# A change to a kernel

A Trainium2 kernel in raw Bass. Each change is traced through the code before it is run; then its result is given, and at the end why.

## The inputs

From the reference program:

~~~python
D_MODEL = 1024
BATCH = 1
SEQ = 256
DEPTH = 2
HEAD_DIM = 64
N_Q_HEADS = 8
N_KV_HEADS = 2
GQA_GROUP = N_Q_HEADS // N_KV_HEADS
ATTN_WIDTH = N_Q_HEADS * HEAD_DIM
KV_WIDTH = N_KV_HEADS * HEAD_DIM
N_CONV_GROUPS = 8
CONV_WIDTH = N_CONV_GROUPS * HEAD_DIM
MIX_WIDTH = ATTN_WIDTH + CONV_WIDTH
CONV_K = 3
WINDOW = 128
BLOCK = 128
D_FF = 2816
NORM_EPS = 1e-6
Q_END = ATTN_WIDTH
K_END = Q_END + KV_WIDTH
V_END = K_END + KV_WIDTH
CB_END = V_END + CONV_WIDTH
CC_END = CB_END + CONV_WIDTH
CH_END = CC_END + CONV_WIDTH
IN_WIDTH = CH_END
DEPTH_2 = 1
N_META = 16
GRID_W = 64
EPS = 1e-6
MLA_HEADS = 8
MLA_NOPE = 128
MLA_ROPE = 64
MLA_V = 128
MLA_Q_RANK = 256
MLA_KV_RANK = 256
MLA_WIDTH = MLA_HEADS * MLA_V
ROPE_BASE = 10000.0
Q_BLOCK = 128
NA_HEADS = 16
NA_HEAD_DIM = 64
NA_WIDTH = NA_HEADS * NA_HEAD_DIM
NA_WIN_R = 8
NA_WIN_C = 16
D_INNER = MLA_WIDTH + NA_WIDTH
IN_SIZES = (MLA_Q_RANK, MLA_KV_RANK, MLA_ROPE, MLA_WIDTH, NA_WIDTH, NA_WIDTH, NA_WIDTH, NA_WIDTH)
def setup_inputs(seed=0):
    out = dict(first_inputs(seed))
    for name, value in second_inputs(seed + 1).items():
        if name != "x":
            out[name + "_2"] = value
    return out
def setup_inputs(seed=0):
    import zlib
    import numpy as np
    out = dict(_drawn_inputs(seed))
    spreads = {}
    factors = {'attn_sink': 4.513,
     'norm_w_2': 6.012,
     'q_lat_norm_w_2': 8.0,
     'kv_lat_norm_w_2': 8.0,
     'mla_qn_w_2': 8.0,
     'mla_qpe_w_2': 8.0,
     'mla_kn_w_2': 8.0,
     'mla_kpe_w_2': 8.0,
     'na_q_norm_w_2': 8.0,
     'na_k_norm_w_2': 8.0,
     'na_meta_bias_2': 3.65}
    for name, (base, spread) in spreads.items():
        noise = np.random.default_rng([zlib.crc32(name.encode()), seed]).standard_normal(out[name].shape)
        drawn = base * np.exp(spread * noise) if base else spread * noise
        out[name] = jnp.asarray(drawn.astype(out[name].dtype))
    for name, factor in factors.items():
        out[name] = (out[name] * factor).astype(out[name].dtype)
    return out
~~~

## The kernel

This version passes the check below. Parts that the changes do not touch are left out, as marked.

~~~python
from contextlib import ExitStack
import numpy as np
import concourse.bass as bass
from concourse import mybir
F32 = mybir.dt.float32
F32R = mybir.dt.float32r
ACT = mybir.ActivationFunctionType
ALU = mybir.AluOpType
AX_X = mybir.AxisListType.X
P = 128
D = 1024
KT = D // P
T = 256
META = 16
TM = T + META
LAYERS = 2
FF = 2816
FT = FF // P
EPS = 1e-6
MASKED = -1e30
HEADS, HD, BLK = 8, 64, 128
QT = HEADS * HD // P
CT = 4
MH, MN, MR = 8, 128, 64
NH = 16
GW, WR, WC = 64, 4, 16
RELR, RELC = 15, 31
SLOTS = 4
PRIME = 1
LEAD = SLOTS - 1
# ... lines 31 to 39 left out
        self.pieces, self.start, self.before, self.w8, self.cols = pieces, start, before, w8, cols
# ... lines 41 to 45 left out
    phases, before, w8 = {}, [0] * SLOTS, 0
# ... lines 47 to 51 left out
        before = [b + u for b, u in zip(before, slot_uses(pieces, start))]
# ... lines 53 to 56 left out
MLA_PIECES = 2 + 1 + 2 + 2 + 2 + 2 + 1 + 8
NA_PIECES = 24
FILL = 8 + 8
FILL0 = MLA_PIECES + NA_PIECES
SECOND = FILL0 + FILL + 8
def mla_outputs():
    outs, piece = [], 0
# ... lines 64 to 73 left out
    outs = [("naq", j, base + j) for j in range(8)]
# ... lines 75 to 78 left out
LAG = 1
NORM_WIDTH = {"kv": 256, "kpe": 64, "ql": 256, "kn": 128, "qn": 128, "qpe": 64, "naq": 64, "nak": 64}
TOKENS = {"kv": TM, "kpe": TM, "ql": T, "kn": TM, "qn": T, "qpe": T, "naq": T, "nak": TM, "gate": T}
G_NORM = 0
G_CONV = G_NORM + 8 * KT
G_SINK = G_CONV + LAYERS * CT * 3
G_HEAD = G_SINK + LAYERS * HEADS
HEAD_GAIN = {"kv": 0, "ql": 2, "kn": 4, "qn": 5, "kpe": 6, "qpe": 7, "naq": 8, "nak": 9}
SMALL = G_HEAD + 10
def build(nc, xT, metaT, w8, wd, small, mats, btab, rope, colmask, metabias, relbias, out):
    with ExitStack() as ctx:
        def sem(name):
            return ctx.enter_context(nc.semaphore(name))
        def sb(name, shape, dt=F32, stack=ctx):
            return stack.enter_context(nc.sbuf_tensor(name, shape, dt))
        x = sb("x_res", [P, KT, TM])
# ... lines 95 to 102 stand in the diff
        g32 = sb("gated_32", [P, 2, T])
# ... lines 104 to 113 stand in the diff
        rop = sb("rope_sb", [P, 2, TM])
        cmask = sb("colmask_sb", [P, GW])
        metab = sb("metabias_sb", [P, NH, META])
        mx = sb("row_max", [P, 2 * NH])
        nm = sb("neg_max", [P, 2 * NH])
        sums = sb("row_sums", [P, 2 * NH])
# ... lines 120 to 125 stand in the diff
            glo = sb("g_lo", [P, FT, T], F32R, first)
            bt = sb("btab_sb", [P, HEADS, 3 * BLK], F32, first)
            q32 = sb("q_32", [P, QT, T], F32, first)
            k32 = sb("k_32", [P, T], F32, first)
            v32 = sb("v_32", [P, 2, P], F32, first)
            cc32 = sb("conv_c", [P, T], F32, first)
            u = sb("conv_u", [P, T + 2], F32, first)
            ya = sb("conv_ya", [P, T], F32, first)
# ... lines 134 to 139 stand in the diff
            kn = sb("k_heads", [P, 8, TM], F32, second)
            qn = sb("q_heads", [P, 8, T], F32, second)
            qp = sb("q_rope", [P, MH // 2, T], F32, second)
# ... lines 143 to 150 stand in the diff
        raw_full = [sem(f"raw_full{s}") for s in range(SLOTS)]
        hi_ready = [sem(f"hi_ready{s}") for s in range(SLOTS)]
        lo_ready = [sem(f"lo_ready{s}") for s in range(SLOTS)]
        w_used = [sem(f"w_used{s}") for s in range(SLOTS)]
# ... lines 155 to 161 stand in the diff
        ln_done, rstd_done = sem("ln_done"), sem("rstd_done")
        h32_done, h_hi, h_lo = sem("h32_done"), sem("h_hi_done"), sem("h_lo_done")
        x_ready = [sem(f"x_ready{p}") for p in range(2)]
        gate_scaled = [sem(f"gate_scaled{p}") for p in range(2)]
        up_scaled = [sem(f"up_scaled{p}") for p in range(2)]
        silu_done = [sem(f"silu_done{p}") for p in range(2)]
        g_mul = [sem(f"g_mul{p}") for p in range(2)]
        g_hi = [sem(f"g_hi_done{p}") for p in range(2)]
        g_lo = [sem(f"g_lo_done{p}") for p in range(2)]
        qkv_done = sem("qkv_done")
        rs2_done = sem("rs2_done")
        vt_done, v_done = sem("vt_done"), sem("v_done")
        cc_done, u_done, y_step = sem("cc_done"), sem("u_done"), sem("y_step")
        m_done, mix_hi, mix_lo = sem("m_done"), sem("mix_hi"), sem("mix_lo")
        sc_done, s_add, mx_done, nm_done = sem("sc_done"), sem("s_add"), sem("mx_done"), sem("nm_done")
# ... lines 177 to 186 stand in the diff
        fill_taken = sem("fill_taken")
        y_done, y_hi, y_lo = sem("y_done"), sem("y_hi_done"), sem("y_lo_done")
        res_done, stored = sem("res_done"), sem("stored")
# ... lines 190 to 192 left out
            return layer * LAYER_USES[ph.slot(i)] + lap + (ph.uses(i) + PRIME)
        def uses0(n):
# ... lines 195 to 208 stand in the diff
            for s in raw_full:
                sp.sem_inc(s, 16 * PRIME)
            for p in range(2):
                half = slice(p * KT // 2, (p + 1) * KT // 2)
                sp.dma_start(x[:, half, 0:T], xT[:, half]).then_inc(x_loaded[p], 16)
            def load(src, cols, slot, count):
                sp.wait_ge(lo_ready[slot], count - 1)
                sp.dma_start(raw[:, slot, 0:cols], src).then_inc(raw_full[slot], 16)
# ... lines 217 to 242 left out
        @block.gpsimd
        def _(pool):
# ... lines 245 to 252 stand in the diff
                    if k == 0:
                        pool.tensor_copy(acc[:, 0:n], sq[:, 0, 0:n]).then_inc(acc_step, 1)
# ... lines 255 to 267 left out
            for l in range(LAYERS):
                add_squares(3 * l + 1)
                for jj in range(CT):
# ... lines 271 to 275 left out
                    for n, at in enumerate((ya, yb, yc)):
                        pool.tensor_scalar(at[:], u[:, 2 - n:T + 2 - n], tap[2 - n], None, ALU.mult).then_inc(y_step, 1)
                    pool.wait_ge(y_step, c * 6 + (3 + PRIME))
                    pool.tensor_tensor(yb[:], yb[:], yc[:], ALU.add).then_inc(y_step, 1)
                    pool.wait_ge(y_step, c * 6 + (4 + PRIME))
                    pool.tensor_tensor(ya[:], ya[:], yb[:], ALU.add).then_inc(y_step, 1)
                    pool.wait_ge(y_step, c * 6 + (5 + PRIME))
                    pool.tensor_tensor(ya[:], ya[:], rs[:, 0, 0:T], ALU.mult).then_inc(y_step, 1)
                add_squares(3 * l + 2)
# ... lines 285 to 301 stand in the diff
                act.sem_inc(s, PRIME)
            act.dma_start(sml[:], small).then_inc(g_loaded, 16)
            def split(slot, cols, count):
                act.wait_ge(raw_full[slot], count * 16)
                act.wait_ge(w_used[slot], count - 1)
                act.activation(whi[:, slot, 0:cols], raw[:, slot, 0:cols], ACT.Copy).then_inc(hi_ready[slot], 1)
# ... lines 308 to 449 left out
            def split2(piece):
                if piece < SECOND:
                    split(piece % SLOTS, PT8, uses2(piece))
            def gate_tanh(j, b):
                if 2 <= j < 8:
                    act.wait_ge(silu_all, j - 1)
                elif j >= 10:
                    act.wait_ge(fill_taken, j - 9)
# ... lines 458 to 464 stand in the diff
                    for piece in pieces[0:1]:
                        split2(piece + LEAD)
# ... lines 467 to 473 left out
                    if g is not None and outs[st["groups"][g][0]][0] in latw:
                        for i in st["groups"][g]:
# ... lines 476 to 479 left out
                            act.activation(yhi[:, off + k * wid:off + (k + 1) * wid], h32[:, c, 0:wid],
                                           ACT.Copy).then_inc(h_hi, 1)
                    i = n - LAG
                    g = st["done_at"].get(i)
                    if g is not None:
                        members = st["groups"][g]
                        kind = outs[members[0]][0]
                        m = st["normed"][members[-1]]
                        act.wait_ge(sq_used[m % 2], 3 * (m % 2) + m // 2 + 1)
# ... lines 489 to 531 stand in the diff
        def _(dve):
            for s in (*lo_ready, *gate_scaled, *up_scaled, *g_mul, *x_ready, s_add, o_done, cc_done, u_done, m_done):
# ... lines 534 to 637 left out
            def denominators(n, a, b, add_sink):
                dve.wait_ge(exp_done, n + 1)
                src = sums
                if add_sink:
                    dve.tensor_tensor(den[:, a:b], sums[:, a:b], es[:, a:b], ALU.add).then_inc(den_done, 1)
                    dve.wait_ge(den_done, n + 1)
                    src = den
                dve.reciprocal(rec[:, a:b], src[:, a:b]).then_inc(rec_done, 1)
# ... lines 646 to 726 left out
            for k in range(KT):
                dve.scalar_tensor_tensor(out=x[:, k, 0:T], in0=x[:, k, 0:T], scalar=sml[:, 6 * KT + k:6 * KT + k + 1],
# ... lines 729 to 735 stand in the diff
            def normed_dst(kind, k, c):
                if kind in latw:
                    return h32[:, c, 0:TOKENS[kind]]
                if kind in ("kpe", "qpe"):
                    return S[:, c % 2, 0:TOKENS[kind]]
                return {"kn": kn, "nak": kn, "qn": qn, "naq": qn}[kind][:, k, :]
            def silu(count, j, gate, taken):
# ... lines 743 to 759 stand in the diff
                    pieces = st["pieces"].get(n, [])
                    for piece in pieces[0:1]:
                        split2(piece + LEAD)
                    i = n - LAG - 2
                    if i in st["ropes"]:
                        c, nt = st["ropes"][i], TOKENS[outs[i][0]]
                        dst = kp[:] if outs[i][0] == "kpe" else qp[:, outs[i][1], :]
# ... lines 767 to 785 left out
                    if g is not None:
                        dve.wait_ge(rstd_done, 8 + g + 1)
                        for i in st["groups"][g]:
# ... lines 789 to 792 left out
                            gain = G_HEAD + HEAD_GAIN[kind] + (k if kind in latw else 0)
# ... lines 794 to 797 left out
                            ins.then_inc(pj_taken, 1)
                    i = n - LAG
                    if 0 <= i < len(outs):
# ... lines 801 to 885 stand in the diff
            for s in w_used:
                pe.sem_inc(s, PRIME)
            def product(o, slot, t, xh, xl, first, last, n=P):
                h, lo = whi[:, slot, t * P:(t + 1) * P], wlo[:, slot, t * P:(t + 1) * P]
                pe.matmul(o, h, xh, start=first, stop=False)
                pe.matmul(o, h, xl, start=False, stop=False)
                return pe.matmul(o, lo, xh, start=False, stop=last)
# ... lines 893 to 1012 left out
            def wout(l, q):
# ... lines 1014 to 1022 left out
                a.then_inc(w_used[s0], 1)
                b.then_inc(w_used[s1], 1)
                for o in range(2, KT):
                    slot = PHASES["wout"].slot(o)
                    pe.wait_ge(lo_ready[slot], uses("wout", o, l))
                    pe.wait_ge(x_ready[o % 2], q * 4 + (o // 2 + PRIME - 4))
                    for k in range(KT):
# ... lines 1030 to 1036 stand in the diff
                qkv(l, l * 3 + 1)
                conv(l)
# ... lines 1039 to 1046 left out
            def begin(piece):
                pe.wait_ge(lo_ready[piece % SLOTS], uses2(piece))
            def run(outs, n):
# ... lines 1050 to 1067 left out
                elif kind in ("kn", "qn", "qpe"):
# ... lines 1069 to 1073 left out
                    for i in range(2):
                        c = src + i * wid
                        mm = product(o[:, 0:TOKENS[kind]], slot, 2 * (k % 4) + i, yhi[:, c:c + wid],
                                     ylo[:, c:c + wid], i == 0, i == 1)
                elif kind == "uv":
                    tt = k % 3
                    if tt == 0:
# ... lines 1081 to 1089 stand in the diff
                        mm = pe.matmul(o[:], yhi[:, c:c + P], wl, start=False, stop=i == 1)
                else:
                    tt = k % 3
# ... lines 1093 to 1099 stand in the diff
                            pe.matmul(b[:], hlo[:, c:c + P], wh, start=False, stop=False)
                            mm = pe.matmul(b[:], hhi[:, c:c + P], wl, start=False, stop=kp_ == 3 and i == 1)
                        return mm
                    if tt == 0:
                        for kp_ in range(3):
                            begin(piece - 3 + kp_)
                            for tile in range(3):
                                mm = values(kp_, tile)
# ... lines 1108 to 1111 left out
            def sums_of(outs, st, n):
                g = st["done_at"].get(n)
                if g is not None:
# ... lines 1115 to 1118 left out
                    for a, i in enumerate(st["groups"][g]):
                        m = st["normed"][i]
                        sum_squares(m % 2, 32 + m // 2 + 1, a == 0, i == st["groups"][g][-1], TOKENS[kind],
# ... lines 1122 to 1134 stand in the diff
                        c, nt = st["ropes"][i], TOKENS[outs[i][0]]
                        pe.wait_ge(pj_taken, st["n0"] + i + 1)
                        if c >= 1:
# ... lines 1138 to 1207 stand in the diff
                    mm = product(o, slot, k, yhi[:, y], ylo[:, y], k == 0, k == KT - 1)
                mm.then_inc(w_used[slot], 1)
# ... lines 1210 to 1230 stand in the diff
                    mm = product(bank[o][:, 0:T], slot, k, yhi[:, y], ylo[:, y], k == 0, k == KT - 1)
                    if k == KT - 1:
                        mm.then_inc(w_used[slot], 1)
            for o in range(2, 8):
                piece = FILL0 + FILL + o
# ... lines 1236 to 1242 stand in the diff
    return n + 1 == len(outs) or outs[n + 1][2] != outs[n][2]
def mid_outputs(outs, n):
    before = 0 if outs is MLA else sum(not ends_piece(MLA, i) for i in range(len(MLA)))
# ... lines 1246 to 1249 left out
    for n, (kind, k, piece) in enumerate(outs):
        st["pieces"][n] = list(range(seen, piece + 1))
        seen = piece + 1
        if kind in NORM_WIDTH:
# ... lines 1254 to 1263 left out
MLA, NA = mla_outputs(), na_outputs()
ST_MLA = structure(MLA, 0, 0, 0, 0)
ST_NA = structure(NA, len(MLA), len(ST_MLA["groups"]), len(ST_MLA["normed"]), MLA_PIECES)
MLA_SCALE = float(np.float32((MN + MR) ** -0.5))
# ... lines 1268 to 1306 left out
    cut = np.cumsum([0, 256, 256, MR, D, D, D, D, D])
    qlat, kvlat, kpe, gmla, naq, nak, nav, gna = (w[:, cut[i]:cut[i + 1]] for i in range(8))
# ... lines 1309 to 1315 left out
    for n, (kind, _, _) in enumerate(MLA):
# ... lines 1317 to 1351 left out
    bias = a["na_rel_bias_2"][0].reshape(NH, -1)
    at = [((np.arange(6)[None, :, None] + 5 - half) * RELC + WC - 1 + c[None, None, :] - c[:, None, None])
          for half in range(2)]
    rel = bias[:, np.concatenate(at, 0)]
# ... lines 1356 to 1370 left out
~~~

## The check

Each version is built for the chip and then run in the instruction-level simulator with its race detector on. The run must end, and the outputs must be finite and agree with the reference within bounds. A version can fail by a data race, a semaphore race, a deadlock, NaN or inf, wrong values, a read of memory that it has not written, or a refusal by the build. The simulator fills memory that was never written with NaN and refuses most reads of bytes that still belong to an earlier tile.

## Change 1, to the kernel above

~~~diff
--- before.py
+++ after.py
@@ -95,8 +95,8 @@
         raw = sb("w_raw", [P, SLOTS, PTD])
         whi = sb("w_hi", [P, SLOTS, PTD], F32R)
         wlo = sb("w_lo", [P, SLOTS, PTD], F32R)
-        hhi = sb("h_hi", [P, KT * TM + P - META], F32R)
-        hlo = sb("h_lo", [P, KT * TM + P - META], F32R)
+        hhi = sb("h_hi", [P, KT * TM], F32R)
+        hlo = sb("h_lo", [P, KT * TM], F32R)
         sq = sb("squares", [P, 2, TM])
         h32 = sb("h_32", [P, 4, TM])
         sg = sb("silu_gate", [P, 2, T])
@@ -104,10 +104,11 @@
         lnv = sb("ln_mean", [P, 2, TM])
         acc = lnv[:, 1]
         rs = sb("rstd", [P, 2, TM])
-        S = sb("scores_sb", [P, 2, 3 * BLK])
-        Pr = sb("probs", [P, 2, 3 * BLK])
-        PT = sb("probs_T", [P, 2, 3 * BLK])
-        O32 = sb("attn_out", [P, 2, D])
+        s_all = sb("scores_sb", [P, 4 * TM])
+        pr_all = sb("probs", [P, 4 * TM])
+        PT = sb("probs_T", [P, 4, 3 * BLK])
+        S, Pr = (a[:, 0:6 * BLK].rearrange("p (s c) -> p s c", s=2) for a in (s_all, pr_all))
+        S4, Pr4 = (a[:].rearrange("p (s c) -> p s c", s=4) for a in (s_all, pr_all))
         sml = sb("small_sb", [P, SMALL])
         mat = sb("mats_sb", [P, 3, P])
         ones = sb("ones_sb", [P, P])
@@ -120,6 +121,7 @@
         es = sb("sink_terms", [P, 2 * HEADS])
         den = sb("denominators", [P, 2 * NH])
         rec = sb("reciprocals", [P, 2 * NH])
+        vmask = sb("meta_rows", [P, 1])
         ident, ones64, rot = mat[:, 0, :], mat[:, 1, :], mat[:, 2, :]
         with ExitStack() as first:
             ghi = sb("g_hi", [P, FT, T], F32R, first)
@@ -134,6 +136,7 @@
             yb = sb("conv_yb", [P, T], F32, first)
             yc = sb("conv_yc", [P, T], F32, first)
             m32 = sb("mix_32", [P, 2, T], F32, first)
+            O32 = sb("attn_out", [P, 2, D // 2], F32, first)
         with ExitStack() as second:
             yhi = sb("y_hi", [P, 16 * T], F32R, second)
             ylo = sb("y_lo", [P, 16 * T], F32R, second)
@@ -143,8 +146,9 @@
             V = sb("v_heads", [P, 3, D], F32, second)
             kp = sb("k_rope", [P, TM], F32, second)
             sgate = sb("silu_all", [P, 8, T], F32, second)
-            rel = sb("rel_bias", [P, 2, 6, GW], F32, second)
-        QL0 = 2 * TM + P - META
+            rel = sb("rel_bias", [P, 4, TM], F32, second)
+        QL0 = 2 * TM
+        KEYS = (0, BLK, TM - BLK)
         latw = {"kv": (0, TM), "ql": (QL0, T)}
         bank = [ctx.enter_context(nc.psum_tensor(f"bank{i}", [P, 512], F32)) for i in range(8)]
         SCORE, TRANS, OUT, SUM = 4, (5, 7), (6, 1), 7
@@ -155,7 +159,7 @@
         x_loaded = [sem(f"x_loaded{p}") for p in range(2)]
         g_loaded = sem("g_loaded")
         c_loaded, b_loaded = sem("c_loaded"), sem("b_loaded")
-        const_set, pad_set = sem("const_set"), sem("pad_set")
+        const_set, second_set = sem("const_set"), sem("second_set")
         sq_done = [sem(f"sq_done{p}") for p in range(2)]
         acc_step, sum_done = sem("acc_step"), sem("sum_done")
         sq_used = [sem(f"sq_used{p}") for p in range(2)]
@@ -177,10 +181,11 @@
         exp_done, den_done, rec_done = sem("exp_done"), sem("den_done"), sem("rec_done")
         tr_done, pt_done, pv_done, o_done = sem("tr_done"), sem("pt_done"), sem("pv_done"), sem("o_done")
         ot_done = sem("ot_done")
+        pn_done = sem("pn_done")
         fx_done = sem("fx_done")
         pj_done, pj_taken = sem("pj_done"), sem("pj_taken")
         rot_done, rt_done, rope_done = sem("rot_done"), sem("rt_done"), sem("rope_done")
-        rel_loaded = [sem(f"rel_loaded{p}") for p in range(2)]
+        rel_loaded = [sem(f"rel_loaded{p}") for p in range(4)]
         rel_ready = sem("rel_ready")
         silu_all = sem("silu_all_done")
         th_done = sem("th_done")
@@ -195,14 +200,20 @@
             return n + PRIME
         def uses2(i):
             return LAYERS * LAYER_USES[i % SLOTS] + i // SLOTS + (1 + PRIME)
-        def y32(y):
-            return (sg if y >= 8 and y // 2 % 2 else g32)[:, y % 2]
+        def unit(v0, step, hh):
+            return v0 + 2 * step + hh
+        U0 = LAYERS * HEADS
+        STEPS0 = LAYERS * HEADS
         def wait_output(eng, outs, n):
             piece = outs[n][2]
             if ends_piece(outs, n):
                 eng.wait_ge(w_used[piece % SLOTS], uses2(piece))
             else:
                 eng.wait_ge(pj_done, mid_outputs(outs, n))
+        def fill_out(m):
+            return bank[6 + m % 2][:, 0:T]
+        def score_bank(step, hh, mla):
+            return bank[2 * (step % 2) + hh if mla else hh][:, 0:TM]
         C_LOADS = 16 * 5
         @block.sync
         def _(sp):
@@ -245,8 +256,6 @@
             pool.sem_inc(y_step, PRIME)
             pool.memset(ones[:], 1.0).then_inc(const_set, 1)
             pool.memset(u[:, 0:2], 0.0).then_inc(const_set, 1)
-            pool.memset(hhi[:, KT * TM:].bitcast(F32), 0.0).then_inc(pad_set, 1)
-            pool.memset(hlo[:, KT * TM:].bitcast(F32), 0.0).then_inc(pad_set, 1)
             def add_squares(q, n=T, tiles=range(KT - 1)):
                 for i, k in enumerate(tiles):
                     pool.wait_ge(sq_done[k % 2], q * 4 + k // 2 + 1)
@@ -285,17 +294,17 @@
                 add_squares(3 * l + 3)
             add_squares(7, TM, range(0, KT, 2))
             pool.wait_ge(fx_done, KT)
-            pool.memset(yhi[:, 2 * TM:QL0].bitcast(F32), 0.0).then_inc(pad_set, 1)
-            pool.memset(ylo[:, 2 * TM:QL0].bitcast(F32), 0.0).then_inc(pad_set, 1)
-            for h in range(NH):
-                if h >= 2:
-                    pool.wait_ge(s_add, LAYERS * HEADS + 2 * (2 * (h - 1)) + PRIME)
-                pool.dma_start(rel[:, h % 2], relbias[h]).then_inc(rel_loaded[h % 2], 16)
-                pool.wait_ge(rel_loaded[h % 2], 16 * (h // 2 + 1))
-                if h == 0:
-                    pool.wait_ge(c_loaded, C_LOADS)
-                pool.tensor_tensor(rel[:, h % 2], rel[:, h % 2],
-                                   cmask[:].unsqueeze(1).broadcast_to([P, 6, GW]), ALU.add).then_inc(rel_ready, 1)
+            pool.wait_ge(c_loaded, C_LOADS)
+            for i in range(2 * NH):
+                h, t = 2 * (i // 4) + i % 2, i // 2 % 2
+                if i >= 4:
+                    pool.wait_ge(nm_done, U0 + 2 * MH + i - 3)
+                pool.dma_start(rel[:, i % 4, 0:T], relbias[h][:, 2 - 2 * t:6 - 2 * t, :].rearrange("p r c -> p (r c)"))\
+                    .then_inc(rel_loaded[i % 4], 16)
+                pool.tensor_copy(rel[:, i % 4, T:TM], metab[:, h, :])
+                pool.wait_ge(rel_loaded[i % 4], 16 * (i // 4 + 1))
+                r4 = rel[:, i % 4, 0:T].rearrange("p (r c) -> p r c", r=4)
+                pool.tensor_tensor(r4, r4, cmask[:].unsqueeze(1).broadcast_to([P, 4, GW]), ALU.add).then_inc(rel_ready, 1)
         @block.scalar
         def _(act):
             for s in (*hi_ready, *silu_done, pt_done):
@@ -458,7 +467,7 @@
                 act.activation(sg[:, j % 2], b, ACT.Tanh, scale=0.5).then_inc(th_done, 1)
             def y_high(y):
                 act.wait_ge(y_done, y + 1)
-                act.activation(yhi[:, y * T:(y + 1) * T], y32(y), ACT.Copy).then_inc(y_hi, 1)
+                act.activation(yhi[:, y * T:(y + 1) * T], g32[:, y % 2], ACT.Copy).then_inc(y_hi, 1)
             def projections(outs, st):
                 for n in range(len(outs) + 4):
                     pieces = st["pieces"].get(n, [])
@@ -489,43 +498,43 @@
                         if g - st["g0"] >= 2:
                             act.wait_ge(pj_taken, st["n0"] + st["groups"][g - 2][-1] + 1)
                         rstd(bank[6 + g % 2][:, 0:TOKENS[kind]], g % 2, NORM_WIDTH[kind], TOKENS[kind], 8 + g + 1)
-                    if outs is NA and 0 <= n - 2 < 8:
-                        y_high(n - 2)
                     for piece in pieces[1:]:
                         split2(piece + LEAD)
-            def probs_T(v):
-                act.wait_ge(tr_done, LAYERS * HEADS + v + 1)
-                b = 2 + v % 2
-                act.activation(PT[:, v % 2, 0:2 * BLK], bank[b][:, 0:2 * BLK], ACT.Copy)
-                act.activation(PT[0:META, v % 2, 2 * BLK:3 * BLK], bank[b][0:META, 2 * BLK:3 * BLK],
-                               ACT.Copy).then_inc(pt_done, 1)
-            def attention(v0, units, scale, from_psum):
-                for i in range(units + 2):
-                    m = i // 2
-                    if i >= 2:
-                        probs_T(v0 + i - 2)
-                    if i < units:
-                        v = v0 + i
-                        act.wait_ge(nm_done, LAYERS * HEADS + v + 1)
-                        src = bank[v % 2][:, 0:TM] if from_psum else S[:, v % 2, 0:TM]
-                        act.activation(Pr[:, v % 2, 0:TM], src, ACT.Exp, bias=nm[:, v % 32:v % 32 + 1], scale=scale,
-                                       accum_out=sums[:, v % 32:v % 32 + 1]).then_inc(exp_done, 1)
-                    if from_psum and i % 2 and m < 8:
-                        gate_tanh(m, sgate[:, m])
-                    if not from_psum and i % 2 == 0 and m < FILL:
-                        split2(FILL0 + m + LEAD)
-                    if not from_psum and i % 2 and m < 8:
-                        act.wait_ge(w_used[(FILL0 + m) % SLOTS], uses2(FILL0 + m))
-                        gate_tanh(8 + m, bank[6 + m % 2][:, 0:T])
+            def probs_T(v0, step):
+                for hh in range(2):
+                    v = unit(v0, step, hh)
+                    act.wait_ge(tr_done, U0 + v + 1)
+                    act.activation(PT[:, v % 4], bank[4 + hh][:, 0:3 * BLK], ACT.Copy).then_inc(pt_done, 1)
+            def attention(v0, steps, mla):
+                for i in range(steps + 3):
+                    if i < steps:
+                        for hh in range(2):
+                            v = unit(v0, i, hh)
+                            act.wait_ge(nm_done, U0 + v + 1)
+                            src = score_bank(i, hh, True) if mla else S4[:, v % 4]
+                            act.activation(Pr4[:, v % 4], src, ACT.Exp, bias=nm[:, v % 32:v % 32 + 1],
+                                           scale=1.0 if mla else -1.0, accum_out=sums[:, v % 32:v % 32 + 1])\
+                               .then_inc(exp_done, 1)
+                    if mla and i < steps:
+                        gate_tanh(i, sgate[:, i])
+                    if 1 <= i <= steps:
+                        probs_T(v0, i - 1)
+                    if not mla and i < FILL:
+                        split2(FILL0 + i + LEAD)
+                    if not mla and i < 8:
+                        act.wait_ge(w_used[(FILL0 + i) % SLOTS], uses2(FILL0 + i))
+                        gate_tanh(8 + i, fill_out(i))
+                    p = (i - 3) // 2
+                    if i >= 3 and i % 2:
+                        for y in (2 * p, 2 * p + 1) if mla else (8 + p,):
+                            y_high(y)
             projections(MLA, ST_MLA)
             act.preload_act_table_set("exp_and_others")
-            attention(0, 2 * MH, MLA_SCALE, True)
+            attention(0, MH, True)
             act.preload_act_table_set("natural_log_exp_and_others")
             projections(NA, ST_NA)
             act.preload_act_table_set("exp_and_others")
-            attention(2 * MH, 2 * NH, 1.0, False)
-            for i in range(8):
-                y_high(8 + i)
+            attention(2 * MH, NH, False)
             for piece in range(FILL0 + FILL, SECOND):
                 split2(piece + LEAD)
         @block.vector
@@ -729,7 +738,12 @@
                                          in1=rs[:, 0, 0:T], op0=ALU.mult, op1=ALU.mult).then_inc(fx_done, 1)
             dve.wait_ge(fx_done, KT)
             dve.wait_ge(c_loaded, C_LOADS)
+            for kind, factor in (("qn", MLA_SCALE), ("qpe", MLA_SCALE), ("naq", HD ** -0.5)):
+                gain = G_HEAD + HEAD_GAIN[kind]
+                dve.tensor_scalar(sml[:, gain:gain + 1], sml[:, gain:gain + 1], factor, None, ALU.mult)
+            dve.reduce_sum(vmask[:], ident[:, P - META:P], AX_X).then_inc(second_set, 1)
             norm(7, TM)
+            dve.wait_ge(second_set, 1)
             def split2(piece):
                 if piece < SECOND:
                     split(piece % SLOTS, PT8, uses2(piece))
@@ -743,17 +757,14 @@
                 dve.wait_ge(th_done, count + 1)
                 dve.scalar_tensor_tensor(out=sgate[:, j], in0=sg[:, count % 2], scalar=1.0, in1=gate,
                                          op0=ALU.add, op1=ALU.mult).then_inc(taken, 1)
-            def y_product(y, b):
-                dve.wait_ge(ot_done, LAYERS * QT + y + 1)
-                if 2 <= y < 10:
-                    dve.wait_ge(y_lo, min(y - 1, 8))
-                elif y >= 10:
-                    dve.wait_ge(y_lo, max(y - 3, 8))
-                dve.scalar_tensor_tensor(out=y32(y), in0=b[:, 0:T], scalar=0.5, in1=sgate[:, y % 8],
+            def y_product(y, o):
+                if y >= 2:
+                    dve.wait_ge(y_lo, y - 1)
+                dve.scalar_tensor_tensor(out=g32[:, y % 2], in0=o, scalar=0.5, in1=sgate[:, y % 8],
                                          op0=ALU.mult, op1=ALU.mult).then_inc(y_done, 1)
             def y_low(y):
                 dve.wait_ge(y_hi, y + 1)
-                dve.tensor_tensor(ylo[:, y * T:(y + 1) * T], y32(y),
+                dve.tensor_tensor(ylo[:, y * T:(y + 1) * T], g32[:, y % 2],
                                   yhi[:, y * T:(y + 1) * T].bitcast(F32), ALU.subtract).then_inc(y_lo, 1)
             def projections(outs, st):
                 for n in range(len(outs) + LAG + 3):
@@ -801,85 +812,78 @@
                         kind, k, _ = outs[i]
                         if kind in ("uv", "nav"):
                             c, tt = divmod(k, 3)
-                            np_ = P if tt < 2 else META
                             wait_output(dve, outs, i)
-                            dve.tensor_copy(V[0:np_, tt, c * 512:(c + 1) * 512], bank[out_bank(outs, i)][0:np_, :])\
-                               .then_inc(pj_taken, 1)
+                            v_out, v_in = V[:, tt, c * 512:(c + 1) * 512], bank[out_bank(outs, i)][:]
+                            if tt < 2:
+                                dve.tensor_copy(v_out, v_in).then_inc(pj_taken, 1)
+                            else:
+                                dve.tensor_scalar(v_out, v_in, vmask[:], None, ALU.mult).then_inc(pj_taken, 1)
                         if kind == "gate":
                             wait_output(dve, outs, i)
                             dve.tensor_copy(sgate[:, k], bank[i % 4][:, 0:T]).then_inc(pj_taken, 1)
-                    if outs is NA and 0 <= n - 3 < 8:
-                        y_low(n - 3)
-                    if outs is NA and 0 <= n - 1 < 8:
-                        y_product(n - 1, bank[4 + (n - 1) % 2])
                     for piece in pieces[1:]:
                         split2(piece + LEAD)
-            def out_second(v, width, dst):
-                dve.wait_ge(pv_done, LAYERS * HEADS + v + 1)
-                dve.wait_ge(rec_done, LAYERS * HEADS + v + 1)
-                dve.tensor_scalar(dst, bank[4 + v % 2][:, 0:width], rec[:, v % 32:v % 32 + 1], None, ALU.mult)\
-                   .then_inc(o_done, 1)
-            def attention(v0, units, width, mla):
-                for i in range(units + 3):
-                    m = i // 2
-                    if i < units:
-                        v = v0 + i
-                        h, t = i // 2, i % 2
-                        c = v % 32
-                        dve.wait_ge(sc_done, LAYERS * HEADS + v + 1)
+            def neg_max(v0, step, mla):
+                for hh in range(2):
+                    v = unit(v0, step, hh)
+                    c, scores = v % 32, score_bank(step, hh, mla)
+                    dve.wait_ge(sc_done, U0 + v + 1)
+                    if mla:
+                        dve.tensor_reduce(nm[:, c:c + 1], scores, AX_X, ALU.max, negate=True).then_inc(nm_done, 1)
+                    else:
+                        i = v - v0
+                        dve.wait_ge(rel_ready, i + 1)
+                        dve.tensor_tensor_reduce(S4[:, v % 4], scores, rel[:, i % 4], -1.0, 3.0e38, ALU.add, ALU.min,
+                                                 nm[:, c:c + 1]).then_inc(nm_done, 1)
+            def normalise(v0, step):
+                v = unit(v0, step, 0)
+                c = v % 32
+                dve.wait_ge(exp_done, U0 + v + 2)
+                dve.reciprocal(rec[:, c:c + 2], sums[:, c:c + 2]).then_inc(rec_done, 1)
+                dve.wait_ge(rec_done, STEPS0 + v // 2 + 1)
+                for hh in range(2):
+                    pr = Pr4[:, (v + hh) % 4]
+                    dve.tensor_scalar(pr, pr, rec[:, c + hh:c + hh + 1], None, ALU.mult).then_inc(pn_done, 1)
+            def attention(v0, steps, mla):
+                for i in range(steps + 3):
+                    if 1 <= i <= steps:
+                        normalise(v0, i - 1)
+                    if i < steps:
+                        neg_max(v0, i, mla)
+                    if mla and i < steps:
+                        silu(i, i, sgate[:, i], silu_all)
+                    if not mla and i < FILL:
+                        split2(FILL0 + i + LEAD)
+                    m = i - 1
+                    if not mla and 0 <= m < 8:
+                        silu(8 + m, m, fill_out(m), fill_taken)
+                    elif not mla and 8 <= m < FILL:
+                        piece, o = FILL0 + m, m - 8
+                        dve.wait_ge(w_used[piece % SLOTS], uses2(piece))
+                        dve.tensor_tensor(x[:, o, 0:T], fill_out(m), x[:, o, 0:T], ALU.add).then_inc(fill_taken, 1)
+                    if i >= 4 and i % 2 == 0:
+                        p = (i - 4) // 2
+                        for y in (2 * p, 2 * p + 1) if mla else (8 + p,):
+                            y_low(y)
+                    if i >= 3 and i % 2:
+                        p = (i - 3) // 2
                         if mla:
-                            dve.reduce_max(mx[:, c:c + 1], bank[v % 2][:, 0:TM], AX_X).then_inc(mx_done, 1)
+                            dve.wait_ge(pv_done, U0 + unit(v0, i - 2, 1) + 1)
+                            for hh in range(2):
+                                y_product(2 * p + hh, bank[6 + p % 2][:, hh * T:(hh + 1) * T])
                         else:
-                            if t == 0:
-                                dve.wait_ge(rel_ready, h + 1)
-                            if i >= 2:
-                                dve.wait_ge(exp_done, LAYERS * HEADS + v - 1)
-                            dve.scalar_tensor_tensor(
-                                out=S[:, v % 2, 0:T], in0=bank[v % 2][:, 0:T], scalar=HD ** -0.5,
-                                in1=rel[:, h % 2, 2 - 2 * t:6 - 2 * t, :].rearrange("p r c -> p (r c)"),
-                                op0=ALU.mult, op1=ALU.add).then_inc(s_add, 1)
-                            dve.scalar_tensor_tensor(
-                                out=S[:, v % 2, T:TM], in0=bank[v % 2][:, T:TM], scalar=HD ** -0.5,
-                                in1=metab[:, h, :], op0=ALU.mult, op1=ALU.add).then_inc(s_add, 1)
-                            dve.wait_ge(s_add, LAYERS * HEADS + 2 * (i + 1) + PRIME)
-                            dve.reduce_max(mx[:, c:c + 1], S[:, v % 2, 0:TM], AX_X).then_inc(mx_done, 1)
-                        dve.wait_ge(mx_done, LAYERS * HEADS + v + 1)
-                        dve.tensor_scalar(nm[:, c:c + 1], mx[:, c:c + 1], -(MLA_SCALE if mla else 1.0), None,
-                                          ALU.mult).then_inc(nm_done, 1)
-                    if i >= 1 and i <= units:
-                        v = v0 + i - 1
-                        denominators(LAYERS * HEADS + v, v % 32, v % 32 + 1, False)
-                    if i >= 3:
-                        h, t = (i - 3) // 2, (i - 3) % 2
-                        out_second(v0 + i - 3, width, O32[:, t, h * width:(h + 1) * width])
-                    if mla and i % 2 and m < 8:
-                        silu(m, m, sgate[:, m], silu_all)
-                    if not mla and i % 2 and m < FILL:
-                        split2(FILL0 + m + LEAD)
-                    m = i // 2 - 1
-                    if not mla and i % 2 == 0 and 0 <= m < FILL:
-                        if m < 8:
-                            silu(8 + m, m, bank[6 + m % 2][:, 0:T], fill_taken)
-                        else:
-                            piece, o = FILL0 + m, m - 8
-                            dve.wait_ge(w_used[piece % SLOTS], uses2(piece))
-                            dve.tensor_tensor(x[:, o, 0:T], bank[6 + m % 2][:, 0:T], x[:, o, 0:T], ALU.add)\
-                               .then_inc(fill_taken, 1)
+                            dve.wait_ge(pv_done, U0 + unit(v0, i - 2, 1) + 1)
+                            y_product(8 + p, bank[2 + p % 2][:, 0:T])
             projections(MLA, ST_MLA)
-            attention(0, 2 * MH, P, True)
+            attention(0, MH, True)
             projections(NA, ST_NA)
-            attention(2 * MH, 2 * NH, HD, False)
-            for i in range(10):
-                if i < 8:
-                    y_product(8 + i, bank[2 + i % 4])
-                if i >= 2:
-                    y_low(8 + i - 2)
+            attention(2 * MH, NH, False)
             for o in range(8):
                 piece = FILL0 + FILL + o
                 split2(piece + LEAD)
                 dve.wait_ge(w_used[piece % SLOTS], uses2(piece))
                 dve.wait_ge(fill_taken, FILL)
-                dve.tensor_tensor(x[:, o, 0:T], bank[(0, 1, 6, 7)[o % 4]][:, 0:T], x[:, o, 0:T], ALU.add)\
+                dve.tensor_tensor(x[:, o, 0:T], bank[o % 4][:, 0:T], x[:, o, 0:T], ALU.add)\
                    .then_inc(res_done, 1)
         @block.tensor
         def _(pe):
@@ -1030,7 +1034,6 @@
                         mm = product(bank[2 + o % 2][:, 0:T], slot, k, ghi[:, k, :], glo[:, k, :], k == 0, k == KT - 1)
                     mm.then_inc(w_used[slot], 1)
             pe.wait_ge(const_set, 2)
-            pe.wait_ge(pad_set, 2)
             with pe.Fori(0, LAYERS) as l:
                 gate_up("gu1", l, 0, l * 3)
                 down("dn1", l, 0, l * 3 + 1)
@@ -1081,9 +1084,8 @@
                         begin(piece)
                     if k == 0:
                         pe.wait_ge(h_lo, 8 * KT + 2)
-                        pe.wait_ge(pad_set, 4)
                     for i in range(2):
-                        c = latw["kv"][0] + i * TM + tt * P
+                        c = latw["kv"][0] + i * TM + KEYS[tt]
                         wh, wl = whi[:, slot, i * 512:(i + 1) * 512], wlo[:, slot, i * 512:(i + 1) * 512]
                         pe.matmul(o[:], yhi[:, c:c + P], wh, start=i == 0, stop=False)
                         pe.matmul(o[:], ylo[:, c:c + P], wh, start=False, stop=False)
@@ -1093,7 +1095,7 @@
                     def values(kp_, tile):
                         s = (piece - 3 + kp_) % SLOTS
                         for i in range(2):
-                            c = (2 * kp_ + i) * TM + tile * P
+                            c = (2 * kp_ + i) * TM + KEYS[tile]
                             b = bank[out_bank(outs, n - tt + tile)]
                             wh, wl = whi[:, s, i * 512:(i + 1) * 512], wlo[:, s, i * 512:(i + 1) * 512]
                             pe.matmul(b[:], hhi[:, c:c + P], wh, start=kp_ + i == 0, stop=False)
@@ -1122,13 +1124,12 @@
                                     6 + g % 2, lhs)
             def projections(outs, st):
                 for n in range(len(outs) + LAG + 2):
-                    nav = n < len(outs) and outs[n][0] == "nav"
                     if n < len(outs):
-                        if nav and outs[n][1] == 0:
-                            pe.wait_ge(y_done, 8)
                         if n >= 4:
                             pe.wait_ge(pj_taken, st["n0"] + n - 3)
                         run(outs, n)
+                    if outs is NA and n == LAG:
+                        pe.wait_ge(y_done, 8)
                     sums_of(outs, st, n - LAG)
                     i = n - LAG - 1
                     if i in st["ropes"]:
@@ -1138,70 +1139,76 @@
                             pe.wait_ge(rt_done, c)
                         pe.matmul(bank[SCORE][:, 0:nt], rot, S[:, c % 2, 0:nt], start=True, stop=True)\
                           .then_inc(rot_done, 1)
-                    if outs is NA and n < 8:
-                        if n == 0:
-                            pe.wait_ge(o_done, LAYERS * HEADS + 2 * MH + PRIME)
-                        if n >= 2:
-                            pe.wait_ge(y_done, n - 1)
-                        feature_major(bank[4 + n % 2], n)
-            def feature_major(b, j):
-                for t in range(2):
-                    tr = pe.transpose(b[:, t * P:(t + 1) * P], O32[:, t, j * P:(j + 1) * P], ident)
-                tr.then_inc(ot_done, 1)
-            def transposes(v):
-                pe.wait_ge(exp_done, LAYERS * HEADS + v + 1)
-                pe.wait_ge(pt_done, LAYERS * HEADS + v - 1 + PRIME)
-                o, pr = bank[2 + v % 2], Pr[:, v % 2]
-                pe.transpose(o[:, 0:BLK], pr[:, 0:BLK], ident)
-                pe.transpose(o[:, BLK:2 * BLK], pr[:, BLK:2 * BLK], ident)
-                pe.transpose(o[0:META, 2 * BLK:3 * BLK], pr[:, 2 * BLK:TM], ident).then_inc(tr_done, 1)
-            def values_of(v, h, width):
-                pe.wait_ge(pt_done, LAYERS * HEADS + v + (1 + PRIME))
-                pe.wait_ge(o_done, LAYERS * HEADS + v - 1 + PRIME)
-                o, pt = bank[4 + v % 2][:, 0:width], PT[:, v % 2]
-                c = slice(h * width, (h + 1) * width)
-                pe.matmul(o, pt[:, 0:BLK], V[:, 0, c], start=True, stop=False)
-                pe.matmul(o, pt[:, BLK:2 * BLK], V[:, 1, c], start=False, stop=False)
-                pe.matmul(o, pt[0:META, 2 * BLK:3 * BLK], V[0:META, 2, c], start=False, stop=True)\
-                  .then_inc(pv_done, 1)
-            def fill(m, half):
+            def scores(v0, step, mla):
+                p, tok = step // 2, slice(step % 2 * P, (step % 2 + 1) * P)
+                for hh in range(2):
+                    v, o = unit(v0, step, hh), score_bank(step, hh, mla)
+                    if mla:
+                        if step >= 2:
+                            pe.wait_ge(exp_done, U0 + v - 3)
+                        pe.matmul(o, qn[:, 2 * p + hh, tok], kn[:, 2 * p + hh, :], start=True, stop=False)
+                    else:
+                        if step >= 1:
+                            pe.wait_ge(nm_done, U0 + v - 1)
+                        r = slice(hh * HD, (hh + 1) * HD)
+                        pe.matmul(o, qn[r, p, tok], kn[r, p, :], start=True, stop=True).then_inc(sc_done, 1)
+                for hh in range(2) if mla else ():
+                    r, o = slice(hh * MR, (hh + 1) * MR), score_bank(step, hh, True)
+                    pe.matmul(o, qp[r, p, tok], kp[r, :], start=False, stop=True).then_inc(sc_done, 1)
+            def transposes(v0, step):
+                for hh in range(2):
+                    v = unit(v0, step, hh)
+                    pe.wait_ge(pn_done, v + 1)
+                    if step >= 1:
+                        pe.wait_ge(pt_done, U0 + v - 1 + PRIME)
+                    for n, c in enumerate(KEYS):
+                        tr = pe.transpose(bank[4 + hh][:, n * BLK:(n + 1) * BLK], Pr4[:, v % 4, c:c + BLK], ident)
+                    tr.then_inc(tr_done, 1)
+            def values_of(v0, step, mla):
+                p, t = step // 2, step % 2
+                if t == 0 and p >= 2:
+                    pe.wait_ge(y_done, 2 * p - 2 if mla else 8 + p - 1)
+                def value(n, hh):
+                    v, h = unit(v0, step, hh), 2 * p + hh
+                    if mla:
+                        at = hh * T + t * P
+                        o, w = bank[6 + p % 2][:, at:at + P], V[:, n, h * P:(h + 1) * P]
+                    else:
+                        o, w = bank[2 + p % 2][hh * HD:(hh + 1) * HD, t * P:(t + 1) * P], V[:, n, h * HD:(h + 1) * HD]
+                    mm = pe.matmul(o, w, PT[:, v % 4, n * BLK:(n + 1) * BLK], start=n == 0, stop=n == 2)
+                    if n == 2:
+                        mm.then_inc(pv_done, 1)
+                if mla:
+                    for hh in range(2):
+                        pe.wait_ge(pt_done, U0 + unit(v0, step, hh) + (1 + PRIME))
+                        for n in range(3):
+                            value(n, hh)
+                else:
+                    pe.wait_ge(pt_done, U0 + unit(v0, step, 1) + (1 + PRIME))
+                    for n in range(3):
+                        for hh in range(2):
+                            value(n, hh)
+            def fill(m):
                 piece = FILL0 + m
-                if half == 0:
-                    begin(piece)
-                    if m >= 2:
-                        pe.wait_ge(fill_taken, m - 1)
-                    if m == 8:
-                        pe.wait_ge(y_lo, 8)
-                for k in range(4 * half, 4 * half + 4):
+                begin(piece)
+                if m >= 2:
+                    pe.wait_ge(fill_taken, m - 1)
+                if m == 8:
+                    pe.wait_ge(y_lo, 8)
+                for k in range(KT):
                     xh, xl = hcols(k) if m < 8 else (yhi[:, k * T:(k + 1) * T], ylo[:, k * T:(k + 1) * T])
-                    mm = product(bank[6 + m % 2][:, 0:T], piece % SLOTS, k, xh, xl, k == 0, k == KT - 1)
-                if half:
-                    mm.then_inc(w_used[piece % SLOTS], 1)
-            def attention(v0, units, width, mla):
-                for i in range(units + 3):
-                    if i < units:
-                        v, h, t = v0 + i, i // 2, i % 2
-                        if i >= 2:
-                            if mla:
-                                pe.wait_ge(exp_done, LAYERS * HEADS + v - 1)
-                            else:
-                                pe.wait_ge(s_add, LAYERS * HEADS + 2 * (i - 1) + PRIME)
-                        o, tok = bank[v % 2][:, 0:TM], slice(t * P, (t + 1) * P)
-                        if mla:
-                            r = h % 2 * MR
-                            pe.matmul(o, qn[:, h, tok], kn[:, h, :], start=True, stop=False)
-                            pe.matmul(o, qp[r:r + MR, h // 2, tok], kp[r:r + MR, :], start=False, stop=True)\
-                              .then_inc(sc_done, 1)
-                        else:
-                            r = h % 2 * HD
-                            pe.matmul(o, qn[r:r + HD, h // 2, tok], kn[r:r + HD, h // 2, :], start=True, stop=True)\
-                              .then_inc(sc_done, 1)
-                    if not mla and i // 2 < FILL:
-                        fill(i // 2, i % 2)
-                    if 3 <= i:
-                        values_of(v0 + i - 3, (i - 3) // 2, width)
-                    if 1 <= i <= units:
-                        transposes(v0 + i - 1)
+                    mm = product(fill_out(m), piece % SLOTS, k, xh, xl, k == 0, k == KT - 1)
+                mm.then_inc(w_used[piece % SLOTS], 1)
+            def attention(v0, steps, mla):
+                for i in range(steps + 2):
+                    if i < steps:
+                        scores(v0, i, mla)
+                        if not mla:
+                            fill(i)
+                    if i >= 2:
+                        values_of(v0, i - 2, mla)
+                    if 1 <= i <= steps:
+                        transposes(v0, i - 1)
             def y_tiles(o, slot, y0):
                 for k in range(KT):
                     y = slice((y0 + k) * T, (y0 + k + 1) * T)
@@ -1210,21 +1217,14 @@
             projections(MLA, ST_MLA)
             pe.wait_ge(rope_done, 1 + MH // 2)
             pe.wait_ge(pj_taken, len(MLA))
-            attention(0, 2 * MH, P, True)
+            attention(0, MH, True)
             projections(NA, ST_NA)
             pe.wait_ge(pj_taken, len(MLA) + len(NA))
-            pe.wait_ge(y_done, 8)
-            attention(2 * MH, 2 * NH, HD, False)
-            pe.wait_ge(o_done, LAYERS * HEADS + 2 * MH + 2 * NH + PRIME)
-            for j in range(4):
-                feature_major(bank[2 + j], j)
+            attention(2 * MH, NH, False)
             for piece in (FILL0 + FILL, FILL0 + FILL + 1):
                 begin(piece)
             pe.wait_ge(fill_taken, FILL)
             for k in range(KT):
-                if k < 4:
-                    pe.wait_ge(y_done, 8 + k + 1)
-                    feature_major(bank[2 + k], 4 + k)
                 pe.wait_ge(y_lo, 8 + k + 1)
                 for o in range(2):
                     slot, y = (FILL0 + FILL + o) % SLOTS, slice((8 + k) * T, (9 + k) * T)
@@ -1236,7 +1236,7 @@
                 begin(piece)
                 if o >= 4:
                     pe.wait_ge(res_done, o - 3)
-                y_tiles(bank[(0, 1, 6, 7)[o % 4]][:, 0:T], piece % SLOTS, 8)
+                y_tiles(bank[o % 4][:, 0:T], piece % SLOTS, 8)
 def out_bank(outs, n):
     return (4, 5, 0, 1, 2, 3)[outs[n][1]] if outs[n][0] == "nav" else n % 4
 def ends_piece(outs, n):
~~~

### Trace

1. Hunks in order.
 - hhi/hlo lose the 112-column pad.
 - S and Pr become views of [P, 4*TM] buffers, with S4/Pr4 as four slots; PT gets four slots.
 - O32 moves to the first scope at half width.
 - vmask is new; rel becomes [P,4,TM]; QL0 = 2*TM; KEYS = (0,128,144).
 - pad_set becomes second_set; pn_done is new; rel_loaded has four members.
 - `unit`, `fill_out` and `score_bank` are new.
 - Pool: the pad memsets go and the rel loop is per unit.
 - ACT: y_high, probs_T and attention are by step.
 - DVE: gains are scaled, vmask is summed, and neg_max, normalise and attention are new.
 - PE: V reads KEYS, attention is rebuilt, and feature_major is gone.
 - The tail uses banks 0 to 3.

2. Space. Removed per partition: pads 2*112*4 = 896 B; O32 2*1024*4 = 8192 B globally, with 4096 B added to the first scope. Added: s_all and pr_all 4*272*4 = 4352 B against 3072 B, so +2560 B; PT +3072 B; vmask 4 B. Global change: -896-8192+2560+3072+4 = -3452 B. First scope: +4096 B, net +644 B. Second scope: rel 4352 B against 3072 B, net -2172 B. Growth is small, and the total cannot be formed from the printed lines.

3. V rows. For tt=2, KEYS gives columns 144..271, so 128 rows cover tokens 144..271, of which the last 16 are meta. `reduce_sum(vmask, ident[:,112:128])` is 1 on rows 112..127 and 0 elsewhere. V tile 2 is masked to those rows. Transposing Pr columns 144..271 gives matching rows; rows 0..111 meet zero V. The key sum is exact. latw's QL0 = 544 and kv chunk 1's tile 2 ends at 272+144+128 = 544, so no pad is read. In hhi the last read is 7*272+272 = KT*TM, in bounds. The tt=2 pass through tensor_scalar has PSUM input, SBUF output and a written pointer scalar; second_set is awaited after norm(7).

4. Do the scaled gains reach readers in order? sml is scaled in place by DVE after c_loaded; its consumers are the later projections on DVE, far behind and with norm(7) and `second_set` between. G_HEAD+5, +7 and +8 are distinct columns, each [P,1] read and written by one instruction. The same-engine wait on second_set comes after all three, and a DVE increment on the fourth follows them in order. sml was loaded long before. The rotation is linear, so scaling qpe before it is sound.

5. MLA scores: banks 2*(step%2)+hh are 0,1,2,3. Step 2 rewrites bank 0 after `exp_done >= U0+v-3`, with v=4: U0+1, which is exp of unit 0, its last reader. For v=5: unit 1, bank 1. Both accumulating groups lie in separate banks. sc_done: the hh=0 rope increments first, so counts follow v. Entry at step 0 follows pj_taken for all MLA.

6. exp: nm_done U0+v+1; Pr4 slot v%4 is rewritten at v+4. Its previous reader is the transposes of v. Does ACT order this? At i, exp of step i precedes probs_T of step i-1, and probs_T of step i-2 was done in iteration i-1, waiting tr_done of step i-2. The slot of step i equals that of step i-2. Closed by `act.wait_ge(tr_done, U0+v+1)`. nm columns: v%32 wraps only across phases, with NA v0=16 and v reaching 47; unit 32 reuses column 0 of MLA, long consumed.

7. normalise: exp_done U0+v+2 covers both units. rec_done >= STEPS0 + v//2 + 1: previously rec_done rose 16 in the layers, once per head, by `denominators(n,...)` whose wait is n+1, so step 0 finishes at 17. Consistent. Pr4 is rewritten in place on DVE, and pn_done counts 2 per step: unit v is v+1. pn_done starts at 0 with no U0, and `pe.wait_ge(pn_done, v+1)` agrees.

8. Transposes: bank 4+hh holds three 128-column blocks, waiting pt_done >= U0+v-1+PRIME. For v=2 that is U0+1+1, meaning probs_T of unit 0, the earlier user of bank 4. For v=3, unit 1. probs_T writes PT[:, v%4] [P,384] from bank columns 0..383, all written. PT slot v%4 at v+4: its reader is values_of(v). PE order at i is values_of(i-2), then transposes(i-1); tr_done of step i-1 therefore follows values_of(i-2) in PE issue, and the page on TensorE says matmuls complete in order. Step s writes the slot of s-2; tr_done(s) at PE iteration s+1 is after values_of(s-1). Closed. At step 0 of NA, v0=16: pt_done has no wait for step 0, but bank 4 was last used by projections, closed by pj_taken.

9. MLA outputs: bank 6+p%2 holds hh*256+t*128, so both heads and both t share one bank as [0,512). Every value group runs n=0..2 to completion before the next starts, so the start clearing bits does not hurt; data stay. pv_done at i=3: unit(v0,1,1)=3, so U0+4. The next use of the bank at p=2 waits y_done >= 2p-2 = 2, both y of p=0. At p=3: 4. Good. PE matmul contracts keys on 128 partitions: out is [V feature, token], so y is feature-major directly.

10. MLA y loops. DVE at odd i=3,5,7,9 gives p=0..3, steps+3 = 11 so i runs 0..10. y_low at even i=4..10, p=0..3: all 8. ACT y_high at odd i=3..9. y_product(2) at i=5 waits y_lo >= 1, and y_low(0,1) came at i=4. y_product(3) waits y_lo 2. Good. Rank of g32 slot: ACT reads before y_lo. silu at i uses sg[:, i%2] and Tanh.

11. MLA deadlock walk at i=3: DVE normalise(2) needs exp(2), from ACT at i=2; neg_max(3) needs scores(3), which need exp of step 1. y_product needs values_of(1), issued by PE at i=3 after scores(3), needing pt of step 1, ACT at i=2 after exp(2), Tanh, then probs_T(1) needing tr(1), PE at i=2, needing pn of step 1, DVE at i=2. ACT at i=3: exp(3) needs neg_max(3), which precedes y_product. y_high waits y_done from DVE i=3. Then DVE i=4 y_low needs y_high. But ACT exp(4) needs DVE neg_max(4), before y_low(i=4). No cycle.

12. NA projections overlap: PE `y_done 8` at n=1 frees banks 6/7 before sums_of uses 6+g%2. Banks 0..3 at n=0: scores consumed by exp; does PE know? PE's last transposes waited pn_done for step 7, which follows exp. Bank 4/5 as SCORE/TRANS: PE n=0 writes bank 0 only; bank 4 is next written by nav. Closed. In NA projections, S[:, ...] for rope is unaffected as NA has none printed as such.

13. NA scores: score_bank(hh) is bank 0/1, one per hh. Wait nm_done >= U0+v-1 for unit v-2, the reader of that bank. The two heads use rows 0..63 and 64..127 of the array: different row tiles, but different banks 0 and 1, so no row-tile collision. fill_out uses banks 6/7; transposes 4/5; values 2/3.

14. NA values: bank[2+p%2][hh*64:(hh+1)*64, t*128:...], hh interleaved over n. Starts: hh=0 clears quadrants 0-1, hh=1 quadrants 2-3, so the open groups are in disjoint quadrants. K=128, column tiles differ, which the PSUM page allows. At t=1, start clears bits of t=0's columns, already finished. The wait `y_done >= 8+p-1` for p=2 is 9, meaning y 8. Good.

15. neg_max NA: rel order `h=2*(i//4)+i%2, t=i//2%2` matches v-v0 = 2*step+hh. S4 = min-scaled: (scores+rel)*-1 then min reduce from 3e38 gives nm = -max; exp with scale -1 yields exp(s-max). Is the builtin's argument order so? The call is `tensor_tensor_reduce(S4, scores, rel, -1.0, 3.0e38, ALU.add, ALU.min, nm)`; the Trainium skill does not say its signature. The Exp scale of -1 and the min fit that order. One PSUM input only. MLA's negate with max yields -max similarly.

16. S4 reuse: DVE writes slot v%4 at step s, read by exp of s-2. DVE has done normalise(s-1), waiting exp_done. Closed. rel slot reuse: Pool waits nm_done >= U0+16+i-3, unit i-4 done. rel's tensor_copy and tensor_tensor touch disjoint columns; rel_ready sits on the latter only. Does the copy complete before it? Each Q7 core serves its own 16 partitions in order, and queue order is FIFO; the race detector is satisfied only if same-engine completion is ordered, and DVE reads the copied columns through rel_ready. The pool's earlier add also trails a wait on rel_loaded. metab and cmask come with c_loaded; i=0..3 memory starts after fx_done as did the removed code. The DMA source `2-2t:6-2t` is rows of six, rearranged contiguous.

17. NA y: i=3..17 odd gives p=0..7; steps+3 = 19, so i reaches 18 and y_low at 4..18 covers p=0..7. ACT to i=17. y_product(8) waits y_lo >= 7: done. PE fill(8) waits y_lo 8: reached at MLA i=10. fill_taken: DVE m=i-1 for i≤16 gives m=0..15; ACT gate_tanh(8+i) at i<8 waits fill_taken >= i-1 for i≥2. At i=2 that is 1, silu(8) at DVE i=1. PE fill(m) needs fill_taken m-1 : fill(2) needs 1. Good; split2 lookahead LEAD=3: piece FILL0+i+3 needs w_used of piece FILL0+i-1, the earlier fill. Closed.

18. Tail: banks 0 and 1 after scores, banks 2 and 3 with o=2,3. Bank 2 was read by y_product(14) and bank 3 by y_product(15). PE waits y_lo 16 in the k loop before o=2. Bank 0/1: last read by neg_max(15), preceding pn_done. Closed.

19. O32 in the first scope: layers' heads are 8*64 = 512 = D//2. In layers PT[:, v%2] and S views of 384 columns over 768 ≤ 1088 hold. The first-scope o_done writes precede the second. sgate overlaying O32 is written after fx_done, which follows all layer work.

20. The forecast is a pass. The riskiest access is Pool's unsignalled meta copy into rel, read by DVE; rel_ready on the following in-order Pool instruction closes it, together with nm_done for reuse. The remaining doubt is that copy's ordering and the reduce instruction's form.

Verdict before the run: it passes the check (chance of passing: 66 in 100).

### Result

The version passed the check. It also gave the right result on a Trainium2 chip.

## Why change 1 passed

A near version deadlocked:

~~~text
DeadlockException: Deadlock detected!
simulate(): machine quiescent with 33 timeline(s) still parked — deadlock:
  core 0 I-2531: parked on SemWait { wait: SyncWait { sync_type: semaphore, id: 161, ant_name: Some("nm_done"), wait_mode: sem_ge_imm, wait_value: Some(33), wait_reg: None }, receive_overhead_ns: 8 }
  core 0 I-4250: parked on SemWait { wait: SyncWait { sync_type: semaphore, id: 107, ant_name: Some("hi_ready3"), wait_mode: sem_ge_imm, wait_value: Some(85), wait_reg: None }, receive_overhead_ns: 7 }
[cut]
~~~

From that version to this one:

~~~diff
--- before.py
+++ after.py
@@ -299,5 +299,5 @@
                 h, t = 2 * (i // 4) + i % 2, i // 2 % 2
                 if i >= 4:
-                    pool.wait_ge(s_add, U0 + i - 3 + PRIME)
+                    pool.wait_ge(nm_done, U0 + 2 * MH + i - 3)
                 pool.dma_start(rel[:, i % 4, 0:T], relbias[h][:, 2 - 2 * t:6 - 2 * t, :].rearrange("p r c -> p (r c)"))\
                     .then_inc(rel_loaded[i % 4], 16)
@@ -835,5 +835,5 @@
                         dve.wait_ge(rel_ready, i + 1)
                         dve.tensor_tensor_reduce(S4[:, v % 4], scores, rel[:, i % 4], -1.0, 3.0e38, ALU.add, ALU.min,
-                                                 nm[:, c:c + 1]).then_inc(s_add, 1)
+                                                 nm[:, c:c + 1]).then_inc(nm_done, 1)
             def normalise(v0, step):
                 v = unit(v0, step, 0)
@@ -1150,5 +1150,5 @@
                     else:
                         if step >= 1:
-                            pe.wait_ge(s_add, U0 + v - v0 - 1 + PRIME)
+                            pe.wait_ge(nm_done, U0 + v - 1)
                         r = slice(hh * HD, (hh + 1) * HD)
                         pe.matmul(o, qn[r, p, tok], kn[r, p, :], start=True, stop=True).then_inc(sc_done, 1)
~~~

In the MLA and NA attention the change drops the `mx_done` step and the separate negation: in the NA phase `tensor_tensor_reduce` alone now writes `nm[:, c:c + 1]`. ACT still waits `act.wait_ge(nm_done, U0 + v + 1)` before each Exp, so the line that keeps the phase alive is `nm[:, c:c + 1]).then_inc(nm_done, 1)`. By the code's own bases the layers leave 16 and MLA's 16 units bring 32; the first NA unit, v = 16, waits for 33. Pool's reuse wait asks 32+i-3, which is 33 at i = 4, and PE's asks U0+v-1, also 33 at v = 18: both mean the first NA unit is done.

The near version put that increment on `s_add`. Pool and PE waited on `s_add` and matched it, but ACT did not. The message shows this: one instruction is parked on `nm_done` for 33. The other is parked on `hi_ready3` for 85, likely DVE in `split2(FILL0 + i + LEAD)` at i = 0: the piece is 44+3 = 47, slot 3, and ACT would raise that semaphore only after its Exp.

The deciding rule, from code and message, is that a wait needs an increment of that same semaphore.

The trace in hindsight. The forecast was right. Steps 6, 13 and 16 decided it with the right thresholds on `nm_done`, and step 16's U0+16 carries the 32 already counted, but none said that the fused reduce is the only NA producer; step 20 named Pool's copy into `rel` as the riskiest access instead. Step 17 walked the fills without noting that ACT's Exp stands in front of `split2`. The pass settles step 15's doubt about the operand order of `tensor_tensor_reduce`, and in the simulator step 16's about the copy. Step 7's 16 counts of `rec_done` and step 19's layer accesses rested partly on left-out lines.

To carry over. When several instructions are fused into one, check that the survivor increments the semaphore that every consumer on every engine waits on, and recount the first threshold from the total the earlier phases leave.
